# A change to a kernel

A Trainium2 kernel in raw Bass. Each change is traced through the code before it is run; then its result is given, and at the end why.

## The inputs

From the reference program:

~~~python
D_MODEL = 1024
BATCH = 1
SEQ = 512
DEPTH = 1
HG_HEADS = 8
HG_DK = 128
HG_DV = 128
HG_CHUNK = 64
RET_HEADS = 4
RET_DK = 256
RET_DV = 512
RET_CHUNK = 128
ROPE_BASE = 10000.0
PEER_HEADS = 8
PEER_NKEYS = 128
PEER_N_EXPERTS = PEER_NKEYS * PEER_NKEYS
PEER_QDIM = 256
PEER_HALF = PEER_QDIM // 2
PEER_TOPK = 16
PEER_BLOCK = 128
NORM_EPS = 1e-6
IN_SIZES = (HG_HEADS * HG_DK, HG_HEADS * HG_DK, HG_HEADS * HG_DV, HG_HEADS * HG_DV,
            RET_HEADS * RET_DK, RET_HEADS * RET_DK, RET_HEADS * RET_DV, RET_HEADS * RET_DV,
            D_MODEL, D_MODEL)
IN_WIDTH = (2 * HG_HEADS * HG_DK + 2 * HG_HEADS * HG_DV + 2 * RET_HEADS * RET_DK
            + 2 * RET_HEADS * RET_DV + 2 * D_MODEL)
CHUNK = 64
Q_BLOCK = 128
MIX = D_MODEL
W_LRU = MIX // 2
LRU_BLOCKS = 8
LRU_BW = W_LRU // LRU_BLOCKS
LRU_C = 8.0
CONV_A = 4
SB_HEADS = 4
SB_DH = MIX // 4 // SB_HEADS
SB_W = SB_HEADS * SB_DH
DF_HEADS = 4
DF_DV = MIX // 4 // DF_HEADS
DF_DQK = DF_DV // 2
CONV_FF = 3
def setup_inputs(seed=0):
    out = dict(first_inputs(seed))
    for name, value in second_inputs(seed + 1).items():
        if name != "x":
            out[name + "_2"] = value
    return out
def setup_inputs(seed=0):
    import zlib
    import numpy as np
    out = dict(_drawn_inputs(seed))
    spreads = {}
    factors = {'hg_norm_w': 3.133,
     'norm1_g_2': 3.236,
     'conv_a_b_2': 8.264,
     'b_rgate_2': 35.489,
     'b_igate_2': 33.208,
     'lam_k1_2': 8.0,
     'subln_g_2': 28.252,
     'norm2_g_2': 11.278,
     'conv_ff_b_2': 23.251,
     'final_g_2': 22.973}
    for name, (base, spread) in spreads.items():
        noise = np.random.default_rng([zlib.crc32(name.encode()), seed]).standard_normal(out[name].shape)
        drawn = base * np.exp(spread * noise) if base else spread * noise
        out[name] = __import__('jax').numpy.asarray(drawn.astype(out[name].dtype))
    for name, factor in factors.items():
        out[name] = (out[name] * factor).astype(out[name].dtype)
    return out
~~~

## The kernel

This version passes the check below. Parts that the changes do not touch are left out, as marked.

~~~python
import numpy as np
import concourse.bass as bass
from concourse import mybir
F32 = mybir.dt.float32
F32R = mybir.dt.float32r
U32 = mybir.dt.uint32
ACT = mybir.ActivationFunctionType
ALU = mybir.AluOpType
AX = mybir.AxisListType
P = 128
D = 1024
T = 512
KT = D // P
TT = T // P
EPS = 1e-6
HG_HEADS, HG_DK = 8, 128
RET_HEADS, RET_DK, RET_DV = 4, 256, 512
# ... lines 18 to 25 stand in the diff
FF = 2816
FF_TILES = FF // P
LAM_INIT = 0.8 - 0.6 * float(np.exp(-0.3 * 0))
LEVELS = [0, 64, 32, 16, 8, 4, 2, 1]
VEC = {}
# ... lines 31 to 38 left out
TAB = {}
# ... lines 40 to 45 left out
STREAM = (("hf", 8), ("hq", 8), ("hi", 8), ("rqk", 16), ("rv", 16), ("hg", 8), ("gate_a", 8), ("w_hg", 8),
          ("gate_b", 8), ("rg", 16), ("w_ret", 16), ("w_out", 8), ("peer_q", 16), ("experts", 256),
          ("in_2", 16), ("values_2", 4), ("out_2", 8), ("up", 44), ("down", 22))
N_STREAM = sum(n for _, n in STREAM)
RAW = 4
class Count:
# ... lines 52 to 56 left out
    def due(self, sem, n=1, back=0):
        self.base[sem.name] = self.base.get(sem.name, 0) + n
        value = least = self.base[sem.name] - back
        for reg, deltas, first in self.loops:
            step = deltas.get(sem.name, 0)
            if step:
                value = value + reg * step
                least += step * first
        assert least >= 0 or isinstance(value, int), sem.name
        return max(value, 0) if isinstance(value, int) else value
    def once(self, body, *args):
        before = dict(self.base)
        body(*args)
        self.delta = {s: v - before.get(s, 0) for s, v in self.base.items() if v != before.get(s, 0)}
    def loop(self, first, end, body):
        start, delta = dict(self.base), self.delta
        self.alone()
        self.base = {s: v - first * delta.get(s, 0) for s, v in start.items()}
        with self.eng.Fori(first, end) as i:
            self.loops.append((i, delta, first))
            body(i)
            self.loops.pop()
        self.base = {s: v + (end - first) * delta.get(s, 0) for s, v in start.items()}
    def repeat(self, n, body):
        self.once(body, 0)
        if n > 1:
            self.loop(1, n, body)
def build(nc, x, weights, vectors, tables, keys, lru_gates, out):
    top = nc.sbuf_base + (-nc.sbuf_base) % 64
    limit = nc.sbuf_usable_end
    def place(name, shape, at, dtype=F32):
        size = int(np.prod(shape[1:])) * 4
        assert top + at + size <= limit, (name, top + at + size, limit)
        return nc.alloc_sbuf_tensor_at(name, shape, dtype, offset=top + at)
    KB = 1024
# ... lines 92 to 94 left out
    h_hi = place("h_hi", [P, KT, T], 32 * KB, F32R)
    h_lo = place("h_lo", [P, KT, T], 48 * KB, F32R)
    X0 = 64 * KB
    resid = place("resid", [P, KT, T], X0)
    SMALL = 80 * KB
# ... lines 100 to 108 left out
    A0 = TAB0 + 4 * TAB["cos"][0]
# ... lines 110 to 112 left out
    def t_(name):
        return tab[:, TAB[name][0]:TAB[name][0] + TAB[name][1]]
# ... lines 115 to 133 left out
    rv = place("ret_v_then_o", [P, TT, RET_HEADS * RET_DV], A0 + 48 * KB)
# ... lines 135 to 140 left out
    decay = place("decay", [P, RET_HEADS, T], X0 + 8 * KB)
    oh_hi = place("o_hg_hi", [P, 8, T], W0, F32R)
    oh_lo = place("o_hg_lo", [P, 8, T], X0, F32R)
    ga = place("gate_a", [P, 8, T], A0 + 16 * KB)
# ... lines 145 to 172 stand in the diff
    val2 = place("val2", [P, TT, 512], A0 + 32 * KB)
    mix_hi = place("mix_hi", [P, 8, T], A0 + 40 * KB, F32R)
    mix_lo = place("mix_lo", [P, 8, T], A0 + 56 * KB, F32R)
    B0 = A0 + 72 * KB
# ... lines 177 to 193 left out
    bank = [nc.alloc_psum_tensor(f"bank{n}", [P, T], F32) for n in range(8)]
    gates = nc.dram_tensor("gates", (T // STAGED_TOKENS, NKEYS, NKEYS, STAGED_TOKENS), F32, kind="Internal").ap()
    def sem(name):
        return nc.alloc_semaphore(name)
    raw_loaded = [sem(f"raw_loaded{n}") for n in range(RAW)]
    gate_in = [sem(f"gate_in{n}") for n in range(4)]
# ... lines 200 to 203 left out
    distance_in, gates_out, out_done = (sem(n) for n in (
        "distance_in", "gates_out", "out_done"))
    hi_split, split_done, hot_gated = (sem(n) for n in (
        "hi_split", "split_done", "hot_gated"))
    tile_done, pair_used, sq_used, lev_done, far_done, o_done = (sem(n) for n in (
        "tile_done", "pair_used", "sq_used", "lev_done", "far_done", "o_done"))
    ret_s_done, ret_o_done, score_done, turned, batch_done, lru_gate_done = (sem(n) for n in (
# ... lines 211 to 213 left out
    acc_read_act, acc_read_dve, tok_read = (sem(n) for n in (
# ... lines 215 to 219 left out
    score_read, scores_copied, best_exp, gate_read, ew_hi_ready, lam_exp = (sem(n) for n in (
# ... lines 221 to 225 left out
    dve_step, eps_set, ones_set, h_ready, bounds_shifted, f_done = (sem(n) for n in (
        "dve_step", "eps_set", "ones_set", "h_ready", "bounds_shifted", "f_done"))
    decay_done, far_e_ready, lev_diff, far_ready, lev_ready, lev_read = (sem(n) for n in (
        "decay_done", "far_e_ready", "lev_diff", "far_ready", "lev_ready", "lev_read"))
    rot_ready, ret_att, normed, gated, chosen_done, best_shifted = (sem(n) for n in (
        "rot_ready", "ret_att", "normed", "gated", "chosen_done", "best_shifted"))
    hot_ready, weighted, ew_ready, x_added, resid_ready, lam_abs = (sem(n) for n in (
# ... lines 233 to 239 left out
    START, at = {}, 0
    for name, n in STREAM:
        START[name] = at
        at += n
    START["end"] = at
    ACT_READ, at = {}, 0
# ... lines 246 to 249 left out
    def one(t, i):
        return t[:, bass.ds(i, 1), :].rearrange("p a n -> p (a n)")
    def f32(t):
        return t.bitcast(F32)
# ... lines 254 to 256 left out
    def _(sp):
        c = Count(sp, sp_passed)
        sp.dma_start(vec[:], vectors).then_inc(consts_in, 16)
        sp.dma_start(tab[:], tables[:, 0:TAB["cos"][0]]).then_inc(consts_in, 16)
        sp.dma_start(resid[:], x).then_inc(x_in, 16)
        sp.dma_start(masks[:].rearrange("p l n -> p (l n)"), tables[:, TAB["levels"][0]:TAB["levels"][0] + len(LEVELS) * P]).then_inc(masks_in, 16)
        sp.dma_start(scan_keep[:], tables[:, TAB["scan_keep"][0]:TAB["scan_keep"][0] + T]).then_inc(masks_in, 16)
        def load(i, slot):
            sp.wait_ge(split_done, c.due(split_done, 1, back=RAW))
            sp.dma_start(w_raw[:, slot, :], weights[bass.ds(i, 1), :, :].rearrange("a p n -> (a p) n")).then_inc(raw_loaded[slot], 16)
        def load_run(first, n):
            def four(i):
                for s in range(RAW):
# ... lines 270 to 291 stand in the diff
            load(N_STREAM - rest % RAW + s, s)
        sp.wait_ge(final_done, c.due(final_done, KT))
        sp.dma_start(out, final[:]).then_inc(out_done, 16)
        sp.wait_ge(out_done, 16)
    @block.gpsimd
    def _(pool):
# ... lines 298 to 300 left out
        def split(slot):
            pair = slot % 2
            pool.wait_ge(raw_loaded[slot], c.due(raw_loaded[slot], 16))
            pool.wait_ge(tile_done, c.due(tile_done, 1, back=2))
            nc.gpsimd.tensor_tensor(w_hi[:, pair, :], w_raw[:, slot, :], one_col.to_broadcast((P, 1024)), ALU.mult).then_inc(hi_split, 1)
            pool.wait_ge(hi_split, c.due(hi_split))
            nc.gpsimd.tensor_tensor(w_lo[:, pair, :], w_raw[:, slot, :], f32(w_hi[:, pair, :]), ALU.subtract).then_inc(split_done, 1)
            pool.wait_ge(split_done, c.due(split_done))
        def four(i):
# ... lines 310 to 326 stand in the diff
    @block.tensor
    def _(pe):
        c = Count(pe, pe_passed)
        mm = nc.tensor.matmul
        def settle():
            pe.wait_ge(acc_read_act, c.due(acc_read_act, 0))
            pe.wait_ge(acc_read_dve, c.due(acc_read_dve, 0))
            pe.wait_ge(tok_read, c.due(tok_read, 0))
        def three(out_, hi, lo, rhs_hi, rhs_lo, first, last):
            mm(out_, hi, rhs_hi, start=first, stop=False)
            mm(out_, hi, rhs_lo, start=False, stop=False)
            return mm(out_, lo, rhs_hi, start=False, stop=last)
        def tile_fm(p, rhs_hi, rhs_lo, acc, first=True, last=True):
            pe.wait_ge(split_done, c.due(split_done))
            for k in range(KT):
                col = slice(k * P, (k + 1) * P)
# ... lines 343 to 355 stand in the diff
                pe.wait_ge(tok_read, c.due(tok_read, TT, back=TT))
                for j in range(4):
                    pe.wait_ge(split_done, c.due(split_done))
                    for k2 in range(2):
                        k = 2 * j + k2
                        col = slice(k2 * 512, k2 * 512 + 512)
                        for tt in range(TT):
                            tok = slice(tt * P, tt * P + P)
                            o = bank[2 + tt][:]
                            mm(o, h_hi[:, k, tok], w_hi[:, j % 2, col], start=k == 0, stop=False)
                            mm(o, h_hi[:, k, tok], w_lo[:, j % 2, col], start=False, stop=False)
                            ins = mm(o, h_lo[:, k, tok], w_hi[:, j % 2, col], start=False, stop=k == KT - 1)
                    ins.then_inc(tile_done, 1)
# ... lines 369 to 379 left out
        def hgrn_head(i):
# ... lines 381 to 388 left out
            pe.wait_ge(acc_read_act, c.due(acc_read_act, 1, back=2))
# ... lines 390 to 446 left out
        def two_deep(i):
            for n in range(2):
                pe.wait_ge(acc_read_dve, c.due(acc_read_dve, 1, back=2))
                tile_fm(0, or_hi[:, 0:8, :], or_lo[0], bank[n][:], last=False)
                tile_fm(1, or_hi[:, 8:16, :], or_lo[1], bank[n][:], first=False)
        c.repeat(4, two_deep)
        pe.wait_ge(h_ready, c.due(h_ready, KT))
        dense_fm(8, h_hi, h_lo, acc_read_dve)
        norm()
        pe.wait_ge(h_ready, c.due(h_ready, KT))
        dense_fm(16, h_hi, h_lo, acc_read_act)
        settle()
        pe.wait_ge(keys_in, c.due(keys_in, 16))
        for tt in range(TT):
            pe.wait_ge(score_read, c.due(score_read, 4, back=4))
            for n in range(16):
                ins = mm(bank[2 + n // 4][:, n % 4 * P:n % 4 * P + P], peer_q[:, n, tt * P:tt * P + P], sub_keys[:, n, :],
# ... lines 464 to 474 stand in the diff
                    pe.wait_ge(gate_read, c.due(gate_read, 2, back=4))
                    for t in range(TOKENS_PER_BATCH):
# ... lines 477 to 488 stand in the diff
                pe.wait_ge(acc_read_act, c.due(acc_read_act, 0))
                def values(i, first, last):
                    for p in range(2):
                        pe.wait_ge(split_done, c.due(split_done))
                        for e in range(2):
                            pe.wait_ge(ew_ready, c.due(ew_ready))
                            for m in range(4):
                                col = slice(e * 512 + m * P, e * 512 + m * P + P)
                                ins = three(banks[m][:], w_hi[:, p, col], w_lo[:, p, col], ew_hi[:, e, :], ew_lo[:, e, :],
                                            first and p == 0 and e == 0, last and p == 1 and e == 1)
                            ins.then_inc(pair_used if e == 0 else tile_done, 1)
                n = GROUP // 4
# ... lines 501 to 507 stand in the diff
        pe.wait_ge(h_ready, c.due(h_ready, KT))
        dense_fm(16, h_hi, h_lo, acc_read_act)
        dense_tm(1)
        settle()
# ... lines 512 to 539 left out
        for h in range(DF_HEADS):
# ... lines 541 to 558 left out
            if h % 2:
                pe.wait_ge(sq_done, c.due(sq_done))
                mm(bank[5][:], t_("halves"), sq[:, h // 2, :], start=True, stop=True).then_inc(sq_used, 1)
# ... lines 562 to 568 left out
        def down(i, first, last):
            for p in range(2):
                pe.wait_ge(split_done, c.due(split_done))
                for n in range(KT):
                    col = slice(n * P, n * P + P)
                    ins = three(bank[n][:], w_hi[:, p, col], w_lo[:, p, col], one(ff_hi, i * 2 + p), one(ff_lo, i * 2 + p),
                                first and p == 0, last and p == 1)
                ins.then_inc(tile_done, 1)
        n = FF_TILES // 2
        c.once(down, 0, True, False)
        c.loop(1, n - 1, lambda i: down(i, False, False))
        c.once(down, n - 1, False, True)
        pe.wait_ge(down_read, c.due(down_read, KT))
        norm()
    @block.scalar
    def _(act):
        c = Count(act, act_passed)
        fn = nc.scalar.activation
# ... lines 587 to 598 stand in the diff
                act.wait_ge(tile_done, c.due(tile_done, 4))
                for tt in range(TT):
                    fn_at(where[:, tt, bass.ds(g * 512, 512)], bank[2 + tt][:], ACT.Copy).then_inc(tok_read, 1)
                    act.wait_ge(tok_read, c.due(tok_read))
            c.repeat(groups, group)
        def norm(src, width=D):
            for k in range(KT):
                act.wait_ge(sq_used, c.due(sq_used, 1, back=2))
                fn(sq[:, k % 2, :], src[:, k, :], ACT.Square).then_inc(sq_done, 1)
                act.wait_ge(sq_done, c.due(sq_done))
            act.wait_ge(sq_used, c.due(sq_used, 0))
            fn(rstd[:], bank[7][:], ACT.Sqrt, scale=1.0 / D, bias=eps[:]).then_inc(root_done, 1)
# ... lines 611 to 615 left out
        fn(tiny[:, 0:16], tiny[:, 0:16], ACT.Exp).then_inc(bounds_exp, 1)
# ... lines 617 to 621 left out
        fn(hb[:], hb[:], ACT.Ln).then_inc(logf_done, 1)
        act.wait_ge(logf_done, c.due(logf_done))
        act.wait_ge(decay_done, c.due(decay_done, HG_HEADS))
        def hgrn_head(i):
            act.wait_ge(o_done, c.due(o_done, 1, back=1))
            fn_at(head_b[:], one(hb, i), ACT.Copy).then_inc(act_step, 1)
            act.wait_ge(act_step, c.due(act_step))
            fn_at(head_k[:], one(hk, i), ACT.Copy).then_inc(act_step, 1)
            act.wait_ge(act_step, c.due(act_step))
            fn_at(head_q[:], one(hq_, i), ACT.Copy).then_inc(act_step, 1)
# ... lines 632 to 639 left out
            for n, (j, bias) in enumerate(((1, None), (2, total[1]), (3, skip[:]), (2, None), (3, total[2]), (3, None))):
                extra = {} if bias is None else {"bias": bias}
                done = far_q_exp if n == 5 else act_step
# ... lines 643 to 690 left out
        def ret_norm(i):
            act.wait_ge(normed, c.due(normed, 0))
            for m in range(4):
                act.wait_ge(sq_used, c.due(sq_used, 1, back=2))
                fn_at(sq[:, m % 2, :], rv[:, m, bass.ds(i * RET_DV, T)], ACT.Square).then_inc(sq_done, 1)
                act.wait_ge(sq_done, c.due(sq_done))
            act.wait_ge(sq_used, c.due(sq_used, 0))
            fn(tmp[:, 0, :], bank[4][:], ACT.Sqrt, scale=1.0 / RET_DV, bias=eps[:]).then_inc(root_done, 1)
# ... lines 699 to 701 left out
        def silu(n):
            def two(i):
                for p in range(2):
                    act.wait_ge(tile_done, c.due(tile_done))
                    act.wait_ge(gated, c.due(gated, 1, back=2))
                    fn(sq[:, p, :], bank[p][:], ACT.Silu).then_inc(acc_read_act, 1)
                    act.wait_ge(acc_read_act, c.due(acc_read_act))
            c.repeat(n // 2, two)
        silu(8)
        evac(8, ga, ACT.Sigmoid)
        act.wait_ge(tile_done, c.due(tile_done, 8))
        evac(8, gb, ACT.Sigmoid)
        silu(16)
        act.wait_ge(gated, c.due(gated, 0))
        act.dma_start(sub_keys[:], keys).then_inc(keys_in, 16)
        act.wait_ge(tile_done, c.due(tile_done, 16))
        act.dma_start(resid[:], x).then_inc(x_in, 16)
        act.wait_ge(tile_done, c.due(tile_done, 8))
        act.wait_ge(acc_read_dve, c.due(acc_read_dve, 24))
        norm(resid)
        evac(16, peer_q)
# ... lines 723 to 759 stand in the diff
                                act.wait_ge(pair_used, c.due(pair_used, 1, back=1))
# ... lines 761 to 770 stand in the diff
        act.wait_ge(x_added, c.due(x_added, 8 * (NKEYS // GROUP)))
        norm(resid)
        act.wait_ge(resid_ready, c.due(resid_ready, KT))
        norm(resid)
        act.wait_ge(lam_abs, c.due(lam_abs))
        fn(tiny[:, 0:4], tiny[:, 4:8], ACT.Exp).then_inc(lam_exp, 1)
        act.wait_ge(lam_exp, c.due(lam_exp))
        act.wait_ge(softplus_done, c.due(softplus_done))
        fn(tiny[:, 58:60], tiny[:, 56:58], ACT.Exp).then_inc(lam_ready, 1)
        act.wait_ge(lam_ready, c.due(lam_ready))
        evac(16, in2)
        evac_tm(1, val2)
        for n in range(LRU_TILES):
            act.wait_ge(lru_gate_done, c.due(lru_gate_done))
            fn(lru[1][:], bank[2][:], ACT.Sigmoid, bias=v("b_r", n)).then_inc(lru_gate_read, 1)
            act.wait_ge(lru_gate_read, c.due(lru_gate_read))
            fn(lru[2][:], bank[3][:], ACT.Sigmoid, bias=v("b_i", n)).then_inc(lru_gate_read, 1)
            act.wait_ge(lru_gate_read, c.due(lru_gate_read))
            fn(lru[3][:], lru[1][:], ACT.Exp, scale=tiny[:, 52 + n:53 + n]).then_inc(act_step, 1)
            act.wait_ge(act_step, c.due(act_step))
            fn(lru[4][:], lru[1][:], ACT.Tanh, scale=tiny[:, 48 + n:49 + n]).then_inc(lru_decays, 1)
            act.wait_ge(lru_decays, c.due(lru_decays))
            act.wait_ge(lru_var, c.due(lru_var))
            fn(lru[4][:], lru[4][:], ACT.Sqrt).then_inc(lru_root, 1)
            act.wait_ge(lru_root, c.due(lru_root))
            fn(lru[5][:], in2[:, 4 + n, :], ACT.Gelu_apprx_tanh).then_inc(lru_gelu, 1)
            act.wait_ge(lru_gelu, c.due(lru_gelu))
            act.wait_ge(mixed_ready, c.due(mixed_ready))
        for h in range(SB_HEADS):
            act.wait_ge(sb_z_read, c.due(sb_z_read, TT))
            for j in range(TT):
                N = T - j * P
                act.wait_ge(sb_sp_ready, c.due(sb_sp_ready, 1, back=2))
                fn(sbt[:, j % 2, 0:N], sbz[:, j, 0:N], ACT.Abs).then_inc(act_step, 1)
# ... lines 805 to 848 left out
    def _(dve):
        c = Count(dve, dve_passed)
        ve = nc.vector
        tt_ = ve.tensor_tensor
        ts = ve.tensor_scalar
# ... lines 854 to 965 left out
        def ret_head(i):
            dve.wait_ge(ret_s_done, c.due(ret_s_done, 0))
            cos, sin = cos_sin[:, 0, :], cos_sin[:, 1, :]
            for n, (src, dst) in enumerate(((rq, rot_q), (rk, rot_k))):
                x1, x2 = one(src, i * 2), one(src, i * 2 + 1)
                for m, (f1, f2, op) in enumerate(((cos, sin, ALU.subtract), (sin, cos, ALU.add))):
# ... lines 972 to 975 left out
                    done = rot_ready if n == m == 1 else dve_step
# ... lines 977 to 996 left out
        def ret_norm(i):
# ... lines 998 to 1000 left out
            for m in range(4):
                o = rv[:, m, bass.ds(i * RET_DV, T)]
                done = normed if m == 3 else dve_step
# ... lines 1004 to 1024 left out
        dve.wait_ge(acc_read_act, c.due(acc_read_act, 8))
        for half in range(2):
            def ret_gate(i):
                for m in range(4):
                    dve.wait_ge(acc_read_act, c.due(acc_read_act))
# ... lines 1030 to 1035 left out
        def merge(i):
            for p in range(2):
                n = i * 2 + p
                dve.wait_ge(tile_done, c.due(tile_done, 2))
                tt_(one(gb, n), one(gb, n), bank[p][:], ALU.mult).then_inc(acc_read_dve, 1)
                dve.wait_ge(acc_read_dve, c.due(acc_read_dve))
                tt_(tmp[:, p, :], one(ga, n), one(gb, n), ALU.add).then_inc(dve_step, 1)
                dve.wait_ge(dve_step, c.due(dve_step))
                pair(one(h_hi, n), one(h_lo, n), tmp[:, p, :], h_ready)
        c.repeat(4, merge)
        dve.wait_ge(x_in, c.due(x_in, 16))
        def to_residual(n):
            def two(i):
                for p in range(2):
                    dve.wait_ge(tile_done, c.due(tile_done))
                    r = one(resid, i * 2 + p)
                    tt_(r, r, bank[p][:], ALU.add).then_inc(acc_read_dve, 1)
                    dve.wait_ge(acc_read_dve, c.due(acc_read_dve))
            c.repeat(n // 2, two)
# ... lines 1055 to 1155 stand in the diff
            dve.wait_ge(resid_ready, c.due(resid_ready))
        normed_pair("norm1")
        lam, u, z, z2, s = v("lam", 0, 4), tiny[:, 0:4], tiny[:, 4:8], tiny[:, 8:12], tiny[:, 12:16]
        ts(z, lam, -1.0, None, ALU.mult).then_inc(dve_step, 1)
        dve.wait_ge(dve_step, c.due(dve_step))
# ... lines 1161 to 1163 left out
        ts(z2, u, 2.0, None, ALU.add).then_inc(dve_step, 1)
        dve.wait_ge(dve_step, c.due(dve_step))
        ve.reciprocal(z2, z2).then_inc(dve_step, 1)
# ... lines 1167 to 1171 left out
        ts(s, z2, 1.0 / 17, 1.0 / 15, ALU.mult, ALU.add).then_inc(dve_step, 1)
        dve.wait_ge(dve_step, c.due(dve_step))
        for odd in (13, 11, 9, 7, 5, 3, 1):
            tt_(s, s, z2, ALU.mult).then_inc(dve_step, 1)
            dve.wait_ge(dve_step, c.due(dve_step))
            ts(s, s, 1.0 / odd, None, ALU.add).then_inc(dve_step, 1)
# ... lines 1178 to 1180 left out
        ts(u, lam, -1.0, 0.0, ALU.mult, ALU.max).then_inc(dve_step, 1)
        dve.wait_ge(dve_step, c.due(dve_step))
        stt(s, s, 2.0, u, ALU.mult, ALU.add).then_inc(dve_step, 1)
        dve.wait_ge(dve_step, c.due(dve_step))
        ts(tiny[:, 48:52], s, 8.0, None, ALU.mult).then_inc(dve_step, 1)
# ... lines 1186 to 1195 left out
        for n in range(LRU_TILES):
# ... lines 1197 to 1200 left out
            for back in (1, 2, 3):
                done = conv_done if back == 3 else dve_step
# ... lines 1203 to 1320 left out
def tables_of_shapes():
# ... lines 1322 to 1335 left out
    half = RET_DK // 2
# ... lines 1337 to 1351 left out
def kernel(**inputs):
# ... lines 1353 to 1365 left out
    at = np.cumsum([0, 1024, 1024, 1024, 1024, 1024, 1024, 2048, 2048, 1024, 1024])
    hq, hf, hi, hg, rq, rk, rv, rg, gate_a, gate_b = (w_in[:, at[n]:at[n + 1]] for n in range(10))
    w2 = a["w_in_2"][0]
    at = np.cumsum([0, 512, 512, 256, 256, 256, 256, 256, 256])
# ... lines 1370 to 1373 left out
    experts = np.concatenate([u_tiles, v_tiles], axis=1).reshape(-1, P, 1024)
# ... lines 1375 to 1389 left out
        np.broadcast_to(lam_qk, (P, 128))], axis=1)
# ... lines 1391 to 1411 left out
~~~

## The check

Each version is built for the chip and then run in the instruction-level simulator with its race detector on. The run must end, and the outputs must be finite and agree with the reference within bounds. A version can fail by a data race, a semaphore race, a deadlock, NaN or inf, wrong values, a read of memory that it has not written, or a refusal by the build. The simulator fills memory that was never written with NaN and refuses most reads of bytes that still belong to an earlier tile. The race detector takes semaphore waits and drains, with what follows from them, as order. Queue order serves between TensorE's matmuls and transposes, except in the row-tile case below; on another engine it does not order a compute instruction's write after an earlier compute instruction's read, whatever the distance. It also counts as data races, when nothing orders them, two engines on one PSUM bank and 32-partition quadrant, reads included; two matmuls from different row tiles of one tiling mode into one bank and quadrant; and two Pool instructions in which different Q7 cores both read or both write the same 16 partitions, the cores being counted from each operand's start partition. A wait on an engine's compute instruction covers its earlier compute instructions. Most reads of SBUF or PSUM bytes last written under another tensor's name are refused, padding included.

## Change 1, to the kernel above

~~~diff
--- before.py
+++ after.py
@@ -18,8 +18,10 @@
 PEER_HEADS, TOPK, NKEYS = 8, 16, 128
 CHOICES = PEER_HEADS * TOPK
 GROUP = 32
+FIRST_KEYS = (8, 4, 4, 4, 0, 4)
 TOKENS_PER_BATCH = 8
 STAGED_TOKENS = 64
+LOTS = P // STAGED_TOKENS
 LRU_TILES = 4
 SB_HEADS, SB_DH = 4, 64
 DF_HEADS, DF_DV, DF_DQK = 4, 64, 32
@@ -145,28 +147,26 @@
     gb = place("gate_b", [P, 8, T], A0 + 32 * KB)
     or_hi = place("o_ret_hi", [P, 16, T], W0, F32R)
     or_lo = [place("o_ret_lo0", [P, 8, T], X0, F32R), place("o_ret_lo1", [P, 8, T], A0, F32R)]
-    scores = place("scores", [P, TT, 16 * NKEYS], A0)
-    peer_q = place("peer_q", [P, 16, T], A0 + 32 * KB)
-    stage = place("gate_stage", [P, NKEYS, STAGED_TOKENS], A0 + 32 * KB)
-    sub_keys = place("sub_keys", [P, 16, NKEYS], A0 + 64 * KB)
-    cand = place("cand", [P, PEER_HEADS, TOPK * TOPK], A0 + 64 * KB)
-    pick = place("pick", [P, CHOICES, TOPK], A0 + 72 * KB)
-    S1 = A0 + 80 * KB
+    expert_w = place("expert_w", [P, GROUP, T], A0)
+    scores = place("scores", [P, TT, 16, NKEYS], A0 + 24 * KB)
+    sub_keys = place("sub_keys", [P, 16, NKEYS], A0 + 56 * KB)
+    hot1 = place("hot1", [P, 2, TOKENS_PER_BATCH, NKEYS], A0 + 56 * KB)
+    peer_q = place("peer_q", [P, 16, T], A0 + 64 * KB)
+    stage = place("gate_stage", [P, NKEYS, STAGED_TOKENS], A0 + 64 * KB)
+    cand = place("cand", [P, PEER_HEADS, TOPK * TOPK], SMALL + 2 * KB)
+    S1 = A0 + 96 * KB
     top_s = place("top_s", [P, 16, TOPK], S1)
     top_u = place("top_u", [P, 16, TOPK], S1 + KB, U32)
     top_f = place("top_f", [P, 16, TOPK], S1 + 2 * KB)
     best_s = place("best_s", [P, PEER_HEADS, TOPK], S1 + 3 * KB)
     best_u = place("best_u", [P, CHOICES], S1 + 3 * KB + 512, U32)
-    row_u = place("row_u", [P, CHOICES], S1 + 4 * KB, U32)
-    row_f = place("row_f", [P, 2, CHOICES], S1 + 4 * KB + 512)
-    chosen = place("chosen", [P, 3, CHOICES], S1 + 5 * KB + 512)
-    denom = place("denom", [P, 2, PEER_HEADS], S1 + 7 * KB)
-    chosen_t = place("chosen_t", [P, 3, P], S1 + 7 * KB + 128)
-    hot1 = place("hot1", [P, 2, TOKENS_PER_BATCH, NKEYS], S1 + 9 * KB)
-    hot2 = place("hot2", [P, 2, TOKENS_PER_BATCH, NKEYS], S1 + 17 * KB)
-    tile_scores = place("tile_scores", [P, 16, NKEYS], SMALL + 2 * KB)
-    g_in = place("gates_in", [P, 4, T], A0)
-    expert_w = place("expert_w", [P, GROUP, T], A0 + 8 * KB)
+    row_u = place("row_u", [P, 2, CHOICES], S1 + KB, U32)
+    row_f = place("row_f", [P, 2, CHOICES], S1 + 4 * KB)
+    chosen = place("chosen", [P, 3, CHOICES], S1 + 5 * KB)
+    denom = place("denom", [P, 2, PEER_HEADS], S1 + 6 * KB + 512)
+    chosen_t = place("chosen_t", [P, 3, P], S1 + 6 * KB + 576)
+    hot2 = place("hot2", [P, 2, TOKENS_PER_BATCH, NKEYS], S1 + 8 * KB + 64)
+    g_in = place("gates_in", [P, 4, T], A0 + 64 * KB)
     ew_hi = place("ew_hi", [P, 2, T], A0 + 72 * KB, F32R)
     ew_lo = place("ew_lo", [P, 2, T], A0 + 76 * KB, F32R)
     in2 = place("in2", [P, 16, T], A0)
@@ -270,22 +270,39 @@
                     load(i * RAW + (first + s), s)
             c.repeat(n // RAW, four)
         load_run(0, START["experts"])
+        load_run(START["experts"], GROUP)
         sp.wait_ge(gates_out, c.due(gates_out, 16 * (T // STAGED_TOKENS)))
+        def load_gates(e, slot):
+            sp.wait_ge(weighted, c.due(weighted, 1, back=4))
+            sp.dma_start(g_in[:, slot, :].rearrange("p (b t) -> p b t", t=STAGED_TOKENS),
+                         gates[:, :, bass.ds(e, 1), :].rearrange("b k a t -> k b (a t)")).then_inc(gate_in[slot], 16)
+        def first_values(i):
+            for s in range(RAW):
+                load_gates(i * (2 * RAW) + s, s)
+            for s in range(RAW // 2):
+                load(START["experts"] + GROUP + i * RAW + s, s)
+            for s in range(RAW):
+                load_gates(i * (2 * RAW) + (RAW + s), s)
+            for s in range(RAW // 2, RAW):
+                load(START["experts"] + GROUP + i * RAW + s, s)
+        c.repeat(GROUP // (2 * RAW), first_values)
+        def more_values(i):
+            for s in range(RAW):
+                load(START["experts"] + GROUP + GROUP // 2 + i * RAW + s, s)
+        c.repeat(GROUP // (2 * RAW), more_values)
         def group(g):
             first = START["experts"] + g * (2 * GROUP)
             def four(i):
                 for s in range(RAW):
                     load(first + i * RAW + s, s)
-                    sp.wait_ge(weighted, c.due(weighted, 1, back=4))
-                    e = g * GROUP + i * RAW + s
-                    sp.dma_start(g_in[:, s, :].rearrange("p (b t) -> p b t", t=STAGED_TOKENS),
-                                 gates[:, :, bass.ds(e, 1), :].rearrange("b k a t -> k b (a t)")).then_inc(gate_in[s], 16)
+                    load_gates(g * GROUP + i * RAW + s, s)
             c.repeat(GROUP // RAW, four)
             def four_values(i):
                 for s in range(RAW):
                     load(first + GROUP + i * RAW + s, s)
             c.repeat(GROUP // RAW, four_values)
-        c.repeat(NKEYS // GROUP, group)
+        c.once(group, 1)
+        c.loop(2, NKEYS // GROUP, group)
         rest = N_STREAM - START["in_2"]
         load_run(START["in_2"], rest - rest % RAW)
         for s in range(rest % RAW):
@@ -310,17 +327,20 @@
             for s in range(RAW):
                 split(s)
         c.repeat(START["experts"] // RAW, four)
-        def token_tile(tt):
+        def gate_lot(lot):
             def two(i):
                 for p in range(2):
-                    pool.wait_ge(hot_ready, c.due(hot_ready))
-                    gate = chosen_t[:, 2, bass.ds((i * 2 + p) * TOKENS_PER_BATCH, TOKENS_PER_BATCH)]
+                    pool.wait_ge(hot_ready, c.due(hot_ready, 2))
+                    at = bass.ds((lot % LOTS) * STAGED_TOKENS + (i * 2 + p) * TOKENS_PER_BATCH, TOKENS_PER_BATCH)
+                    gate = chosen_t[:, 2, at]
                     nc.gpsimd.tensor_tensor(hot1[:, p], hot1[:, p], gate.unsqueeze(2).to_broadcast((P, TOKENS_PER_BATCH, NKEYS)),
                                             ALU.mult).then_inc(hot_gated, 1)
-                    pool.wait_ge(hot_gated, c.due(hot_gated))
-            c.repeat(P // TOKENS_PER_BATCH // 2, two)
-        c.repeat(TT, token_tile)
-        rest = N_STREAM - START["experts"]
+            c.repeat(STAGED_TOKENS // TOKENS_PER_BATCH // 2, two)
+        for lot in range(TT * LOTS):
+            if lot < len(FIRST_KEYS) and FIRST_KEYS[lot]:
+                c.repeat(FIRST_KEYS[lot] // RAW, four)
+            gate_lot(lot)
+        rest = N_STREAM - START["experts"] - sum(FIRST_KEYS)
         c.repeat(rest // RAW, four)
         for s in range(rest % RAW):
             split(s)
@@ -343,13 +363,15 @@
                 ins = three(acc, w_hi[:, p, col], w_lo[:, p, col], rhs_hi[:, k, :], rhs_lo[:, k, :],
                             first and k == 0, last and k == KT - 1)
             ins.then_inc(tile_done, 1)
-        def dense_fm(n, rhs_hi, rhs_lo, read):
-            settle()
+        def tiles_fm(n, rhs_hi, rhs_lo, read):
             def two(i):
                 for p in range(2):
                     pe.wait_ge(read, c.due(read, 1, back=2))
                     tile_fm(p, rhs_hi, rhs_lo, bank[p][:])
             c.repeat(n // 2, two)
+        def dense_fm(n, rhs_hi, rhs_lo, read):
+            settle()
+            tiles_fm(n, rhs_hi, rhs_lo, read)
         def dense_tm(groups):
             settle()
             def group(g):
@@ -464,11 +486,12 @@
                          start=n % 4 == 0, stop=n % 4 == 3)
             ins.then_inc(score_done, 1)
         pe.wait_ge(score_read, c.due(score_read, 0))
-        def token_tile(tt):
+        def turn():
             pe.wait_ge(chosen_done, c.due(chosen_done))
             for n in range(3):
                 ins = nc.tensor.transpose(bank[6][:, n * P:n * P + P], chosen[:, n, :], t_("identity"))
             ins.then_inc(turned, 1)
+        def gate_lot():
             def two(i):
                 for p in range(2):
                     pe.wait_ge(hot_gated, c.due(hot_gated))
@@ -477,12 +500,16 @@
                         ins = mm(bank[2 + 2 * p + t // 4][:, t % 4 * P:t % 4 * P + P], hot2[:, p, t, :], hot1[:, p, t, :],
                                  start=t % 4 == 0, stop=t % 4 == 3)
                     ins.then_inc(batch_done, 1)
-            c.repeat(P // TOKENS_PER_BATCH // 2, two)
-        c.repeat(TT, token_tile)
+            c.repeat(STAGED_TOKENS // TOKENS_PER_BATCH // 2, two)
+        for lot in range(TT * LOTS):
+            if lot < len(FIRST_KEYS) and FIRST_KEYS[lot]:
+                tiles_fm(FIRST_KEYS[lot], h_hi, h_lo, acc_read_act)
+            if lot % LOTS == 0:
+                turn()
+            gate_lot()
+        tiles_fm(GROUP - sum(FIRST_KEYS), h_hi, h_lo, acc_read_act)
         pe.wait_ge(gate_read, c.due(gate_read, 0))
-        def group(g):
-            pe.wait_ge(x_added, c.due(x_added, 0))
-            dense_fm(GROUP, h_hi, h_lo, acc_read_act)
+        def expert_values():
             for half in range(2):
                 banks = [bank[(2 + half * 4 + m) % 8] for m in range(4)]
                 pe.wait_ge(x_added, c.due(x_added, 4, back=8))
@@ -501,7 +528,13 @@
                 c.once(values, 0, True, False)
                 c.loop(1, n - 1, lambda i: values(i, False, False))
                 c.once(values, n - 1, False, True)
-        c.repeat(NKEYS // GROUP, group)
+        expert_values()
+        def group(g):
+            pe.wait_ge(x_added, c.due(x_added, 0))
+            dense_fm(GROUP, h_hi, h_lo, acc_read_act)
+            expert_values()
+        c.once(group, 1)
+        c.loop(2, NKEYS // GROUP, group)
         pe.wait_ge(x_added, c.due(x_added, 0))
         norm()
         norm()
@@ -587,12 +620,11 @@
         def fn_at(*args, **kw):
             c.alone()
             return fn(*args, **kw)
-        def evac(n, where, func=ACT.Copy, scale=1.0):
+        def evac(n, where, func=ACT.Copy, scale=1.0, first=0):
             def two(i):
                 for p in range(2):
                     act.wait_ge(tile_done, c.due(tile_done))
-                    fn_at(one(where, i * 2 + p), bank[p][:], func, scale=scale).then_inc(acc_read_act, 1)
-                    act.wait_ge(acc_read_act, c.due(acc_read_act))
+                    fn_at(one(where, i * 2 + (first + p)), bank[p][:], func, scale=scale).then_inc(acc_read_act, 1)
             c.repeat(n // 2, two)
         def evac_tm(groups, where):
             def group(g):
@@ -723,37 +755,39 @@
         for tt in range(TT):
             act.wait_ge(score_done, c.due(score_done))
             for n in range(4):
-                fn(scores[:, tt, n * 512:n * 512 + 512], bank[2 + n][:], ACT.Copy).then_inc(score_read, 1)
-                act.wait_ge(score_read, c.due(score_read))
-        def token_tile(tt):
-            act.wait_ge(chosen_done, c.due(chosen_done, 1, back=1))
-            fn_at(tile_scores.rearrange("p a n -> p (a n)"), one(scores, tt), ACT.Copy).then_inc(scores_copied, 1)
-            act.wait_ge(scores_copied, c.due(scores_copied))
+                fn(scores[:, tt, n * 4:n * 4 + 4, :].rearrange("p a n -> p (a n)"), bank[2 + n][:], ACT.Copy).then_inc(score_read, 1)
+        def shares():
             act.wait_ge(best_shifted, c.due(best_shifted))
             fn(best_s[:], best_s[:], ACT.Exp).then_inc(best_exp, 1)
-            act.wait_ge(best_exp, c.due(best_exp))
-            def staged(s):
-                act.wait_ge(gates_out, c.due(gates_out, 16, back=16))
-                def two(i):
-                    for p in range(2):
-                        act.wait_ge(batch_done, c.due(batch_done))
-                        for b in range(2):
-                            t0 = i * (2 * TOKENS_PER_BATCH) + p * TOKENS_PER_BATCH + 4 * b
-                            fn_at(stage[:, :, bass.ds(t0, 4)].rearrange("p k t -> p t k"),
-                               bank[2 + 2 * p + b][:].rearrange("p (t k) -> p t k", k=NKEYS), ACT.Copy).then_inc(gate_read, 1)
-                            act.wait_ge(gate_read, c.due(gate_read))
-                c.repeat(STAGED_TOKENS // TOKENS_PER_BATCH // 2, two)
-                act.dma_start(gates[bass.ds(tt * (P // STAGED_TOKENS) + s, 1), :, :, :].rearrange("b k a t -> k (b a t)"),
-                              stage[:].rearrange("p a t -> p (a t)")).then_inc(gates_out, 16)
-            for s in range(P // STAGED_TOKENS):
-                staged(s)
-        c.repeat(TT, token_tile)
-        act.wait_ge(gates_out, c.due(gates_out, 0))
-        def group(g):
-            evac(GROUP, expert_w, ACT.Gelu_apprx_tanh)
-            act.wait_ge(weighted, c.due(weighted, GROUP))
+        def staged(lot):
+            act.wait_ge(gates_out, c.due(gates_out, 16, back=16))
+            def two(i):
+                for p in range(2):
+                    act.wait_ge(batch_done, c.due(batch_done))
+                    for b in range(2):
+                        t0 = i * (2 * TOKENS_PER_BATCH) + p * TOKENS_PER_BATCH + 4 * b
+                        fn_at(stage[:, :, bass.ds(t0, 4)].rearrange("p k t -> p t k"),
+                              bank[2 + 2 * p + b][:].rearrange("p (t k) -> p t k", k=NKEYS), ACT.Copy).then_inc(gate_read, 1)
+            c.repeat(STAGED_TOKENS // TOKENS_PER_BATCH // 2, two)
+            act.wait_ge(gate_read, c.due(gate_read, 2 * STAGED_TOKENS // TOKENS_PER_BATCH))
+            act.dma_start(gates[lot:lot + 1, :, :, :].rearrange("b k a t -> k (b a t)"),
+                          stage[:].rearrange("p a t -> p (a t)")).then_inc(gates_out, 16)
+        tile = 0
+        for lot in range(TT * LOTS):
+            if lot < len(FIRST_KEYS) and FIRST_KEYS[lot]:
+                evac(FIRST_KEYS[lot], expert_w, ACT.Gelu_apprx_tanh, first=tile)
+                tile += FIRST_KEYS[lot]
+            if lot % LOTS == 0:
+                shares()
+                act.wait_ge(chosen_done, c.due(chosen_done))
+            staged(lot)
+        evac(GROUP - tile, expert_w, ACT.Gelu_apprx_tanh, first=tile)
+        act.wait_ge(gates_out, c.due(gates_out, 16))
+        def expert_values():
             for half in range(2):
                 def values(i):
+                    if half == 0:
+                        act.wait_ge(weighted, c.due(weighted, 4))
                     for p in range(2):
                         for e in range(2):
                             if e == 0:
@@ -761,10 +795,14 @@
                             else:
                                 act.wait_ge(tile_done, c.due(tile_done, 1, back=1))
                             fn_at(ew_hi[:, e, :], one(expert_w, i * 4 + p * 2 + e), ACT.Copy).then_inc(ew_hi_ready, 1)
-                            act.wait_ge(ew_hi_ready, c.due(ew_hi_ready))
                 c.repeat(GROUP // 4, values)
             act.wait_ge(ew_ready, c.due(ew_ready, 2 * GROUP))
-        c.repeat(NKEYS // GROUP, group)
+        expert_values()
+        def group(g):
+            evac(GROUP, expert_w, ACT.Gelu_apprx_tanh)
+            expert_values()
+        c.once(group, 1)
+        c.loop(2, NKEYS // GROUP, group)
         act.wait_ge(tile_done, c.due(tile_done, 0))
         act.dma_start(lru_w[:], lru_gates).then_inc(lru_in, 16)
         act.dma_start(distance[:], tables[:, TAB["distance"][0]:TAB["distance"][0] + T]).then_inc(distance_in, 16)
@@ -1055,101 +1093,124 @@
         to_residual(8)
         normed_pair("norm_ffn")
         NEG = -3.0e38
-        def best16(values, top, index):
-            ve.max(top[:, 0:8], values).then_inc(dve_step, 1)
-            dve.wait_ge(dve_step, c.due(dve_step))
-            ve.max_index(index[:, 0:8], top[:, 0:8], values).then_inc(dve_step, 1)
-            dve.wait_ge(dve_step, c.due(dve_step))
-            ve.match_replace(values, top[:, 0:8], values, NEG).then_inc(dve_step, 1)
-            dve.wait_ge(dve_step, c.due(dve_step))
-            ve.max(top[:, 8:16], values).then_inc(dve_step, 1)
-            dve.wait_ge(dve_step, c.due(dve_step))
-            ve.max_index(index[:, 8:16], top[:, 8:16], values).then_inc(dve_step, 1)
-            dve.wait_ge(dve_step, c.due(dve_step))
-        def token_tile(tt):
-            dve.wait_ge(scores_copied, c.due(scores_copied))
-            for n in range(16):
-                best16(tile_scores[:, n, :], top_s[:, n, :], top_u[:, n, :])
+        def best16(rows):
+            for values, top, index in rows:
+                ve.max(top[:, 0:8], values).then_inc(dve_step, 1)
+            dve.wait_ge(dve_step, c.due(dve_step, len(rows)))
+            for values, top, index in rows:
+                ve.max_index(index[:, 0:8], top[:, 0:8], values).then_inc(dve_step, 1)
+            dve.wait_ge(dve_step, c.due(dve_step, len(rows)))
+            for values, top, index in rows:
+                ve.match_replace(values, top[:, 0:8], values, NEG).then_inc(dve_step, 1)
+            dve.wait_ge(dve_step, c.due(dve_step, len(rows)))
+            for values, top, index in rows:
+                ve.max(top[:, 8:16], values).then_inc(dve_step, 1)
+            dve.wait_ge(dve_step, c.due(dve_step, len(rows)))
+            for values, top, index in rows:
+                ve.max_index(index[:, 8:16], top[:, 8:16], values).then_inc(dve_step, 1)
+            dve.wait_ge(dve_step, c.due(dve_step, len(rows)))
+        def choose_halves(tt):
+            dve.wait_ge(score_read, c.due(score_read, 4))
+            best16([(scores[:, tt, n, :], top_s[:, n, :], top_u[:, n, :]) for n in range(16)])
             ve.tensor_copy(top_f[:], top_u[:]).then_inc(dve_step, 1)
-            dve.wait_ge(dve_step, c.due(dve_step))
             by_half = top_s[:].rearrange("p (h two) r -> p two h r", two=2)
             shape = (P, PEER_HEADS, TOPK, TOPK)
             tt_(cand[:].rearrange("p h (a b) -> p h a b", b=TOPK), by_half[:, 0].unsqueeze(3).to_broadcast(shape),
                 by_half[:, 1].unsqueeze(2).to_broadcast(shape), ALU.add).then_inc(dve_step, 1)
-            dve.wait_ge(dve_step, c.due(dve_step))
-            for h in range(PEER_HEADS):
-                best16(cand[:, h, :], best_s[:, h, :], best_u[:, h * TOPK:h * TOPK + TOPK])
+            dve.wait_ge(dve_step, c.due(dve_step, 2))
+        def choose(tt):
+            best16([(cand[:, h, :], best_s[:, h, :], best_u[:, h * TOPK:h * TOPK + TOPK]) for h in range(PEER_HEADS)])
             ve.tensor_copy(denom[:, 0, :], best_s[:, :, 0]).then_inc(dve_step, 1)
-            dve.wait_ge(dve_step, c.due(dve_step))
+            ts(row_u[:, 0, :], best_u[:], 4, None, ALU.logical_shift_right).then_inc(dve_step, 1)
+            ts(row_u[:, 1, :], best_u[:], 15, None, ALU.bitwise_and).then_inc(dve_step, 1)
+            dve.wait_ge(dve_step, c.due(dve_step, 3))
             tt_(best_s[:], best_s[:], denom[:, 0, :].unsqueeze(2).to_broadcast((P, PEER_HEADS, TOPK)), ALU.subtract).then_inc(best_shifted, 1)
-            dve.wait_ge(best_shifted, c.due(best_shifted))
-            ts(row_u[:], best_u[:], 4, None, ALU.logical_shift_right).then_inc(dve_step, 1)
-            dve.wait_ge(dve_step, c.due(dve_step))
-            ve.tensor_copy(row_f[:, 0, :], row_u[:]).then_inc(dve_step, 1)
-            dve.wait_ge(dve_step, c.due(dve_step))
-            ts(row_u[:], best_u[:], 15, None, ALU.bitwise_and).then_inc(dve_step, 1)
-            dve.wait_ge(dve_step, c.due(dve_step))
-            ve.tensor_copy(row_f[:, 1, :], row_u[:]).then_inc(dve_step, 1)
+            ve.tensor_copy(row_f[:], row_u[:]).then_inc(dve_step, 1)
             dve.wait_ge(dve_step, c.due(dve_step))
             keys_by_half = top_f[:].rearrange("p (h two) r -> p two h r", two=2)
+            shape = (P, PEER_HEADS, TOPK, TOPK)
+            pick = [scores[:, tt, :, :].rearrange("p a n -> p (a n)"), cand[:].rearrange("p h n -> p (h n)")]
             for n in range(2):
-                tt_(pick[:], row_f[:, n, :].unsqueeze(2).to_broadcast((P, CHOICES, TOPK)),
+                tt_(pick[n].rearrange("p (c r) -> p c r", r=TOPK), row_f[:, n, :].unsqueeze(2).to_broadcast((P, CHOICES, TOPK)),
                     t_("iota16").unsqueeze(1).to_broadcast((P, CHOICES, TOPK)), ALU.is_equal).then_inc(dve_step, 1)
-                dve.wait_ge(dve_step, c.due(dve_step))
-                tt_(pick[:].rearrange("p (h k) r -> p h k r", k=TOPK), pick[:].rearrange("p (h k) r -> p h k r", k=TOPK),
-                    keys_by_half[:, n].unsqueeze(2).to_broadcast(shape), ALU.mult).then_inc(dve_step, 1)
-                dve.wait_ge(dve_step, c.due(dve_step))
-                ve.tensor_reduce(chosen[:, n, :], pick[:], AX.X, ALU.add).then_inc(dve_step, 1)
-                dve.wait_ge(dve_step, c.due(dve_step))
+            dve.wait_ge(dve_step, c.due(dve_step, 2))
+            for n in range(2):
+                p4 = pick[n].rearrange("p (h k r) -> p h k r", k=TOPK, r=TOPK)
+                tt_(p4, p4, keys_by_half[:, n].unsqueeze(2).to_broadcast(shape), ALU.mult).then_inc(dve_step, 1)
+            dve.wait_ge(dve_step, c.due(dve_step, 2))
+            for n in range(2):
+                ve.tensor_reduce(chosen[:, n, :], pick[n].rearrange("p (c r) -> p c r", r=TOPK), AX.X, ALU.add).then_inc(dve_step, 1)
             dve.wait_ge(best_exp, c.due(best_exp))
             ve.tensor_reduce(denom[:, 0, :], best_s[:], AX.X, ALU.add).then_inc(dve_step, 1)
-            dve.wait_ge(dve_step, c.due(dve_step))
+            dve.wait_ge(dve_step, c.due(dve_step, 3))
             ve.reciprocal(denom[:, 1, :], denom[:, 0, :]).then_inc(dve_step, 1)
             dve.wait_ge(dve_step, c.due(dve_step))
             tt_(chosen[:, 2, :].rearrange("p (h k) -> p h k", k=TOPK), best_s[:],
                 denom[:, 1, :].unsqueeze(2).to_broadcast((P, PEER_HEADS, TOPK)), ALU.mult).then_inc(chosen_done, 1)
-            dve.wait_ge(chosen_done, c.due(chosen_done))
-            dve.wait_ge(turned, c.due(turned))
-            dve.wait_ge(hot_gated, c.due(hot_gated, P // TOKENS_PER_BATCH, back=P // TOKENS_PER_BATCH))
-            ve.tensor_copy(chosen_t[:], bank[6][:, 0:3 * P].rearrange("p (a n) -> p a n", n=P)).then_inc(dve_step, 1)
-            dve.wait_ge(dve_step, c.due(dve_step))
+        def one_hots(lot):
             def two(i):
                 for p in range(2):
                     dve.wait_ge(batch_done, c.due(batch_done, 1, back=2))
-                    at = bass.ds((i * 2 + p) * TOKENS_PER_BATCH, TOKENS_PER_BATCH)
+                    at = bass.ds((lot % LOTS) * STAGED_TOKENS + (i * 2 + p) * TOKENS_PER_BATCH, TOKENS_PER_BATCH)
                     big = (P, TOKENS_PER_BATCH, NKEYS)
-                    for key, hot, done in ((1, hot2, dve_step), (0, hot1, hot_ready)):
+                    for key, hot in ((1, hot2), (0, hot1)):
                         tt_(hot[:, p], chosen_t[:, key, at].unsqueeze(2).to_broadcast(big),
-                            t_("iota128").unsqueeze(1).to_broadcast(big), ALU.is_equal).then_inc(done, 1)
-                        dve.wait_ge(done, c.due(done))
-            c.repeat(P // TOKENS_PER_BATCH // 2, two)
-        for tt in range(TT):
-            token_tile(tt)
+                            t_("iota128").unsqueeze(1).to_broadcast(big), ALU.is_equal).then_inc(hot_ready, 1)
+            c.repeat(STAGED_TOKENS // TOKENS_PER_BATCH // 2, two)
+        choose_halves(0)
+        choose(0)
+        for lot in range(TT * LOTS):
+            tt = lot // LOTS
+            if lot % LOTS == 0:
+                dve.wait_ge(turned, c.due(turned))
+                if tt:
+                    dve.wait_ge(hot_gated, c.due(hot_gated, P // TOKENS_PER_BATCH))
+                else:
+                    dve.wait_ge(score_read, c.due(score_read, 0) + 4 * (TT - 1))
+                ve.tensor_copy(chosen_t[:], bank[6][:, 0:3 * P].rearrange("p (a n) -> p a n", n=P)).then_inc(dve_step, 1)
+                dve.wait_ge(dve_step, c.due(dve_step))
+            one_hots(lot)
+            if tt + 1 < TT:
+                if lot % LOTS == 0:
+                    choose_halves(tt + 1)
+                else:
+                    choose(tt + 1)
         c.base[acc_read_act.name] = ACT_READ["experts"]
         c.base[tile_done.name] = START["experts"]
+        def weigh(i):
+            for s in range(4):
+                dve.wait_ge(acc_read_act, c.due(acc_read_act))
+                dve.wait_ge(gate_in[s], c.due(gate_in[s], 16))
+                e = one(expert_w, i * 4 + s)
+                tt_(e, e, g_in[:, s, :], ALU.mult).then_inc(weighted, 1)
+        def low_parts(i):
+            for e in range(4):
+                dve.wait_ge(ew_hi_ready, c.due(ew_hi_ready))
+                tt_(ew_lo[:, e % 2, :], one(expert_w, i * 4 + e), f32(ew_hi[:, e % 2, :]), ALU.subtract).then_inc(ew_ready, 1)
+        def add_values(half):
+            dve.wait_ge(tile_done, c.due(tile_done, GROUP // 2))
+            for m in range(4):
+                r = resid[:, half * 4 + m, :]
+                tt_(r, r, bank[(2 + half * 4 + m) % 8][:], ALU.add).then_inc(x_added, 1)
+        dve.wait_ge(tile_done, c.due(tile_done, GROUP))
+        def weigh_and_split(i):
+            weigh(i)
+            dve.wait_ge(weighted, c.due(weighted, 4))
+            low_parts(i)
+        c.repeat(GROUP // 4, weigh_and_split)
+        add_values(0)
+        c.repeat(GROUP // 4, low_parts)
+        add_values(1)
         def group(g):
-            def four(i):
-                for s in range(4):
-                    dve.wait_ge(acc_read_act, c.due(acc_read_act))
-                    dve.wait_ge(gate_in[s], c.due(gate_in[s], 16))
-                    e = one(expert_w, i * 4 + s)
-                    tt_(e, e, g_in[:, s, :], ALU.mult).then_inc(weighted, 1)
-                    dve.wait_ge(weighted, c.due(weighted))
-            c.repeat(GROUP // 4, four)
+            c.repeat(GROUP // 4, weigh)
+            dve.wait_ge(weighted, c.due(weighted, GROUP))
             dve.wait_ge(tile_done, c.due(tile_done, GROUP))
             for half in range(2):
-                def values(i):
-                    for e in range(4):
-                        dve.wait_ge(ew_hi_ready, c.due(ew_hi_ready))
-                        tt_(ew_lo[:, e % 2, :], one(expert_w, i * 4 + e), f32(ew_hi[:, e % 2, :]), ALU.subtract).then_inc(ew_ready, 1)
-                        dve.wait_ge(ew_ready, c.due(ew_ready))
-                c.repeat(GROUP // 4, values)
-                dve.wait_ge(tile_done, c.due(tile_done, GROUP // 2))
-                for m in range(4):
-                    r = resid[:, half * 4 + m, :]
-                    tt_(r, r, bank[(2 + half * 4 + m) % 8][:], ALU.add).then_inc(x_added, 1)
-                    dve.wait_ge(x_added, c.due(x_added))
-        c.repeat(NKEYS // GROUP, group)
+                c.repeat(GROUP // 4, low_parts)
+                add_values(half)
+        c.once(group, 1)
+        c.loop(2, NKEYS // GROUP, group)
+        dve.wait_ge(x_added, c.due(x_added, 8 * (NKEYS // GROUP)))
         inverse_root()
         for k in range(KT):
             stt(resid[:, k, :], resid[:, k, :], v("final", k), rstd[:], ALU.mult, ALU.mult).then_inc(resid_ready, 1)
~~~

### Trace

**1. Hunks in order.**
- Constants: `FIRST_KEYS = (8, 4, 4, 4, 0, 4)`, sum 24; `LOTS = 128/64 = 2`.
- Layout: `expert_w` to A0, `scores` to A0+24K, `sub_keys` and `hot1` to A0+56K, `peer_q`, `stage` and `g_in` to A0+64K, `cand` to SMALL+2K, S1 to A0+96K; `row_u` aliases `top_u`; `pick` and `tile_scores` go.
- SP: the first 32 key tiles load before the `gates_out` wait; `load_gates` is interleaved with the first values.
- Pool: key splits between gate lots; `hot_ready` counted by 2; the self-wait on `hot_gated` goes.
- PE: `tiles_fm`, `turn`, `gate_lot`, `expert_values`; banks 0-1, 2-5, 6.
- ACT: `evac` takes `first` and loses its self-wait; lots replace token tiles; the `gates_out` and `weighted` waits change.
- DVE: batched `best16`, split `choose`, `one_hots`, `weigh`, `low_parts`.

**2. Layout.** `expert_w` is 32 × 2 KB, A0..A0+64K. Tiles 0-11 lie below `scores`; 12-15, 16-19, 20-23 and 24-27 cover `scores` of token tiles 0, 1, 2 and 3; 28-31 cover `hot1`. Is any evacuated too early?
- Lot 2 evacuates 12-15. ACT took the first `chosen_done` at lot 0, which follows every use of `scores[:, 0]`.
- Lot 3 evacuates 16-19 after the second `chosen_done`, taken at lot 2. Lot 5 evacuates 20-23 after the third, at lot 4.
- Tiles 24-31 follow the fourth, at lot 6, and every `batch_done`, so PE is finished with `hot1`.

All four are closed by `act.wait_ge(chosen_done, c.due(chosen_done))` or by the `batch_done` waits.

**3. Small buffers.** `chosen` ends at S1+6K+512, `denom` at +576, and `chosen_t` (1536 bytes) at S1+8K+64, exactly where `hot2` begins. `hot2` ends at A0+112K+64. TAB0 and the TAB widths are left out, so the total cannot be formed. `row_u` (1 KB) replaces `top_u` after the `top_f` copy, which `dve.wait_ge(dve_step, c.due(dve_step, 2))` covers.

**4. `hot1` over `sub_keys`.** DVE first writes `hot1` in lot 0. After `choose_halves(0)` its `score_read` base is 4, and `c.due(score_read, 0) + 4 * (TT - 1)` gives 16, which is every score evacuation. ACT reaches 16 only after PE's last score matmul, so the keys are no longer being read. The base stays 4, so `choose_halves(1)` waits for 8, which is right.

**5. Batched `best16`.** Max, index, replace, max and index run as five passes, each with `c.due(dve_step, len(rows))` behind it. In-place `match_replace` follows the index pass; the second max follows the replacement. In `choose`, `denom[:, 0]` is overwritten only after `best_exp`, which follows the subtract that read it. The last write of `chosen` has no self-wait, but the next use on DVE is behind `turned`, which PE raises after `chosen_done`.

**6. One-hots, Pool and PE.** Each batch adds 2 to `hot_ready` and Pool waits for 2, so both halves are written before `hot_gated`. PE reads after `hot_gated`; DVE reuses a slot with `batch_done` back=2. `chosen_t` is overwritten for token tile 1 at `hot_gated` ≥ 16, the number of batches of token tile 0. Bank 6 is rewritten by a turn only after the next `chosen_done`, which DVE raises after copying bank 6. Banks 2-5 keep `gate_read`; key tiles use banks 0-1 only.

**7. `evac` without its self-wait.** Consumers on PE and DVE wait on `acc_read_act`. ACT's own later reads are the question. `peer_q` is read by PE behind `settle()`. `expert_w` is read by ACT after `weighted`, which follows DVE's `acc_read_act` wait. For the HGRN buffers, the wait on `logf_done` covers earlier ACT instructions; where those evacuations stand is left out.

**8. Interleaving across queues.** Lot 0: Pool splits 8, PE multiplies 8, ACT evacuates 8, then the turn and four trips of two batches. Lot 4 has no key tiles on any of the three queues. After lot 7 all three handle the remaining 8. SP's load of the last of the 32 key tiles needs splits that do not depend on `gates_out`. No cycle appears up to here.

**9. `gates_out` on ACT.** Each `staged(lot)` runs `act.wait_ge(gates_out, c.due(gates_out, 16, back=16))`. `due` first adds 16 to the base, then subtracts `back` from the returned value only.
- Lot 0: base 16, waits for 0. Lot 1: base 32, waits for 16. Lot 4: base 80, waits for 64. Lot 7: base 128, waits for 112.
- The inner `c.repeat` does not touch `gates_out`: it is not in that delta, so the loop restores its base unchanged.

After the loop stands `act.wait_ge(gates_out, c.due(gates_out, 16))`: base 144, value 144. The eight DMAs each add 16, which makes 128. SP's own line agrees: `c.due(gates_out, 16 * (T // STAGED_TOKENS))` is 128. The removed line used `c.due(gates_out, 0)`, which returned 128. Does anything else raise this semaphore? The only printed increment is the `gates` DMA in `staged`, and it runs eight times. ACT itself would have to issue a ninth, and it is stopped at the wait.

**10. What follows from the stop.** SP passes at 128 and loads gates; DVE weighs the first four tiles, then waits on `ew_hi_ready` in `low_parts`. ACT never issues the `ew_hi` copy, so `ew_ready` never rises and PE waits in `values`. Pool stalls on `tile_done`, then SP on `split_done`. Every engine ends blocked.

**11. Remaining places.** The first values' `load_gates` slots 0-3 recur with `weighted` back=4, matching DVE's order. `g_in` and `ew_hi` cover `stage` bytes, and gates reach `g_in` only after SP's 128. The later groups count 32 evacuations and 32 weighings each, consistent with `c.once(group, 1)`.

**12. Weighing.** Nothing traced before ACT's final `gates_out` wait races or reads stale bytes. The wait for 144 against a maximum of 128 holds on every schedule, so a hang is the forecast. The space total and the left-out evacuations remain as small doubts.

Verdict before the run: it deadlocks (chance of passing: 3 in 100).

### Result

The version deadlocked.

~~~text
DeadlockException: Deadlock detected!
simulate(): machine quiescent with 45 timeline(s) still parked — deadlock:
  core 0 I-12192: parked on SemWait { wait: SyncWait { sync_type: semaphore, id: 162, ant_name: Some("ew_hi_ready"), wait_mode: sem_ge_imm, wait_value: Some(1), wait_reg: None }, receive_overhead_ns: 7 }
  core 0 I-14031: parked on SemWait { wait: SyncWait { sync_type: semaphore, id: 193, ant_name: Some("weighted"), wait_mode: sem_ge_reg, wait_value: None, wait_reg: Some("SP_tmp_290") }, receive_overhead_ns: 0 }
  core 0 I-1540: parked on SemWait { wait: SyncWait { sync_type: semaphore, id: 125, ant_name: Some("tile_done"), wait_mode: sem_ge_reg, wait_value: None, wait_reg: Some("Pool_tmp_1523") }, receive_overhead_ns: 35 }
  core 0 I-4943: parked on SemWait { wait: SyncWait { sync_type: semaphore, id: 194, ant_name: Some("ew_ready"), wait_mode: sem_ge_imm, wait_value: Some(1), wait_reg: None }, receive_overhead_ns: 29 }
[cut]
~~~

## Trying a fix

Step 9 found it: ACT's final `gates_out` wait asks for 144 of 128. Its own line is cut from the message. Step 10 gives the printed ones: `ew_hi_ready` and `ew_ready` at 1 for DVE and PE, `tile_done` for Pool, `weighted` for SP. The count must add 0.

~~~diff
--- before.py
+++ after.py
@@ -783,5 +783,5 @@
             staged(lot)
         evac(GROUP - tile, expert_w, ACT.Gelu_apprx_tanh, first=tile)
-        act.wait_ge(gates_out, c.due(gates_out, 16))
+        act.wait_ge(gates_out, c.due(gates_out, 0))
         def expert_values():
             for half in range(2):
~~~

With 0 added, ACT waits for 128, which its eight DMAs supply, and the wait still holds `ew_hi` off the bytes of `stage` until the last DMA has read them. The first values then run: 32 `weighted`, 64 `ew_ready` and 32 value tiles agree across queues, and later groups repeat those counts. No space changes. The risk is a fault that the hang hid, likely in a left-out reader of an evacuated buffer. Chance of passing: 87 in 100.

The patched version passed the check.

The run confirms the patch, which was not run on a chip. It cures the fault, undoes only the faulty count and gives up no overlap; no printed line repeats the slip. Two statements are false. "Step 10 gives the printed ones" fails for SP, which step 10 puts on `split_done`. "The count must add 0" is too strong: `c.due(gates_out, 16, back=16)` would also return 128, and no printed line uses the base later.

## Why change 1 failed

The rule comes from the code of `due`: the count is added to the base for good, and `back` lowers only the value returned. After calls that have counted every increment, a wait for the total therefore asks for the base as those calls left it. Before the change, `c.due(gates_out, 0)` kept to this. A chip would hang too (not run): the Trainium skill's page "Debugging Trainium Hangs" lists an unsatisfiable semaphore wait as a cause.

The trace in hindsight. The forecast of a deadlock was right. Step 9 decided it: `base 144, value 144` against eight DMAs of 16, 128 in all; the recount agrees.

Step 10's waits of DVE, PE and Pool stand. Step 10 is false on SP: it names `split_done`, but the message parks SP on `weighted`. DVE stops after four weighings, and the second trip of `first_values` opens with a `load_gates` that asks for `weighted` at 5. The four value loads before it need only the splits of key tiles, which are done. The deadlock itself does not depend on this.

Step 8 is false where it says that the load of the last key tile needs splits that do not depend on `gates_out`. That load needs 28 key tiles split, and Pool splits the last eight only after its gate batches of lot 7. The later batches of that lot need `gate_read` from `staged(7)`, which ACT enters after waiting for `gates_out` at 112. Seven DMAs that ACT issues itself supply that count, and SP's wait for 128 comes after the load, so there is still no cycle.

Step 3 left the space total open because the TAB widths are not printed; the run shows that the build accepted it. Step 7 left the HGRN evacuations open; the patched version passed with the same `evac`, so the check finds no race there.

To carry over. When the counted loop before a final wait is rewritten, recompute the helper's running total: if earlier calls have already counted every increment, with or without `back`, the final wait must ask for no more than that total.
